# A change to a kernel

A Trainium2 kernel in Tile for eight cores. Each change is traced through the code before it is run; then its result is given, and at the end why.

## The inputs

From the reference program:

~~~python
D_MODEL = 1024
BATCH = 1
SEQ = 256
DEPTH = 1
HEAD_DIM = 64
N_ATTN_HEADS = (D_MODEL // 2) // HEAD_DIM
ATTN_WIDTH = N_ATTN_HEADS * HEAD_DIM
MOBA_BLOCK = 256
MOBA_TOPK = 3
Q_CHUNK = 128
SGU_WIDTH = D_MODEL // 2
N_SGU_GROUPS = 8
SGU_GROUP_DIM = SGU_WIDTH // N_SGU_GROUPS
SGU_CHUNK = 128
D_FF = 4 * D_MODEL
N_MOD = 6
IN_WIDTH = 3 * ATTN_WIDTH + 2 * SGU_WIDTH + 2 * D_MODEL
EPS = 1e-6
kernel_name = "hybrid_moba_gmlp_adaln_block"
_first_inputs = setup_float32
_narrow_inputs = setup_float32
_drawn_inputs = setup_float32
def setup_float32(seed: int = 0) -> dict:
    key = jax.random.key(0)
    ks = jax.random.split(key, 16)
    f32 = jnp.float32
    nrm = lambda k, shape, s: jax.random.normal(k, shape, f32) * s
    return {
        "x": nrm(ks[0], (BATCH, SEQ, D_MODEL), 1.0),
        "c": nrm(ks[1], (BATCH, D_MODEL), 1.0),
        "w_ada": nrm(ks[2], (DEPTH, D_MODEL, N_MOD * D_MODEL), 0.5 * D_MODEL ** -0.5),
        "b_ada": nrm(ks[3], (DEPTH, N_MOD * D_MODEL), 0.01),
        "g_mix": 1.0 + nrm(ks[4], (DEPTH, D_MODEL), 0.01),
        "w_in": nrm(ks[5], (DEPTH, D_MODEL, IN_WIDTH), D_MODEL ** -0.5),
        "w_proj_attn": nrm(ks[6], (DEPTH, ATTN_WIDTH, D_MODEL), ATTN_WIDTH ** -0.5),
        "g_sgu": 1.0 + nrm(ks[7], (DEPTH, SGU_WIDTH), 0.01),
        "w_sgu": nrm(ks[8], (DEPTH, N_SGU_GROUPS, SGU_CHUNK, SGU_CHUNK), SGU_CHUNK ** -0.5),
        "b_sgu": 1.0 + nrm(ks[9], (DEPTH, N_SGU_GROUPS, SGU_CHUNK), 0.01),
        "w_proj_sgu": nrm(ks[10], (DEPTH, SGU_WIDTH, D_MODEL), SGU_WIDTH ** -0.5),
        "w_out": nrm(ks[11], (DEPTH, D_MODEL, D_MODEL), D_MODEL ** -0.5),
        "g_ffn": 1.0 + nrm(ks[12], (DEPTH, D_MODEL), 0.01),
        "w_ff1": nrm(ks[13], (DEPTH, D_MODEL, D_FF), D_MODEL ** -0.5),
        "w_ff2": nrm(ks[14], (DEPTH, D_FF, D_MODEL), D_FF ** -0.5),
        "g_final": 1.0 + nrm(ks[15], (D_MODEL,), 0.01),
    }
def setup_float32(seed=0):
    import zlib
    import numpy as np
    out = dict(_first_inputs(seed))
    spreads = {}
    factors = {'b_ada': 3.749, 'g_mix': 8.0, 'g_sgu': 8.0, 'b_sgu': 8.0, 'g_ffn': 8.0, 'g_final': 5.676}
    for name, (base, spread) in spreads.items():
        noise = np.random.default_rng([zlib.crc32(name.encode()), seed]).standard_normal(out[name].shape)
        drawn = base * np.exp(spread * noise) if base else spread * noise
        out[name] = jnp.asarray(drawn.astype(out[name].dtype))
    for name, factor in factors.items():
        out[name] = (out[name] * factor).astype(out[name].dtype)
    return out
def setup_float32(seed=0):
    out = dict(_narrow_inputs(seed))
    wider = {'g_sgu': 10.09, 'b_sgu': 7.06, 'g_ffn': 6.21, 'g_final': 6.26}
    for name, times in wider.items():
        mean = out[name].mean()
        out[name] = (mean + times * (out[name] - mean)).astype(out[name].dtype)
    return out
def setup_float32(seed=0):
    import zlib
    import numpy as np
    out = dict(_drawn_inputs(seed))
    spreads = {}
    factors = {}
    for name, (base, spread) in spreads.items():
        noise = np.random.default_rng([zlib.crc32(name.encode()), seed]).standard_normal(out[name].shape)
        drawn = base * np.exp(spread * noise) if base else spread * noise
        out[name] = jnp.asarray(drawn.astype(out[name].dtype))
    for name, factor in factors.items():
        out[name] = (out[name] * factor).astype(out[name].dtype)
    return out
def setup_inputs():
    return {k: jnp.asarray(v).astype(jnp.bfloat16) for k, v in setup_float32(0).items()}
~~~

## The kernel

This version passes the check below.

~~~python
from concourse import mybir, bass
bf = mybir.dt.bfloat16
f32 = mybir.dt.float32
ACT = mybir.ActivationFunctionType
OP = mybir.AluOpType
AX = mybir.AxisListType
ALL = ("core_a", "core_b", "hbm")
EPS = 1e-6
def input_shard_spec():
    return {
        "c": (None, ALL),
        "w_ada": (None, ALL, None),
        "w_proj_attn": (None, None, ALL),
        "w_proj_sgu": (None, None, ALL),
        "w_out": (None, None, ALL),
        "g_sgu": (None, ALL),
        "w_sgu": (None, ALL, None, None),
        "b_sgu": (None, ALL, None),
        "w_ff1": (None, None, ALL),
        "w_ff2": (None, ALL, None),
        "g_final": (ALL,),
    }
def kernel(tc, ins, outs):
    nc = tc.nc
    with tc.sbuf_pool(name="sb", bufs=1) as sb, tc.psum_pool(name="ps", bufs=1) as pp, tc.manual_schedule():
        body(tc, nc, sb, pp, ins, outs)
def body(tc, nc, sb, pp, ins, outs):
    def T(name, shape, dt=bf):
        return sb.tile(shape, dt, name=name)
    def P(bank, shape, dt=f32, name=None):
        return pp.tile(shape, dt, tag=f"b{bank}", name=name or f"ps{nc.next_id()}")
    cT = T("cT", [128, 1])
    stk = T("stk", [48, 128])
    stg = [T(f"stg{h}", [8, 128]) for h in "ab"]
    ada0 = T("ada0", [128, 2048])
    ada1 = T("ada1", [128, 4096])
    x = T("x", [128, 2, 1024])
    wa = T("wa", [128, 8, 5, 64])
    wg = T("wg", [128, 2, 8, 128])
    wsg = T("wsg", [128, 128])
    bsg = T("bsg", [1, 128])
    gsg = T("gsg", [128, 1])
    gfb = T("gfb", [128, 128])
    wpa = T("wpa", [128, 4, 128])
    wps = T("wps", [128, 4, 128])
    wo = T("wo", [128, 8, 128])
    wf1 = T("wf1", [128, 8, 512])
    wf2 = T("wf2", [128, 4, 1024])
    e0 = T("e0", [128, 8, 16], f32)
    e0b = T("e0b", [128, 8, 8], f32)
    e0c = T("e0c", [128, 8, 3], f32)
    e0d = T("e0d", [128, 8, 1], f32)
    e1 = T("e1", [128, 8, 2], f32)
    e2o = T("e2o", [128, 4, 256])
    e2s = T("e2s", [128, 4, 256])
    tok = [(0, 64), (64, 128), (128, 256)]
    TW = [64, 64, 128]
    e3 = [T(f"e3{p}", [128, 8, TW[p]]) for p in range(3)]
    e4 = [T(f"e4{p}", [128, 8, TW[p] + 2 * (p == 1)]) for p in range(3)]
    s4 = T("s4", [8, 256])
    parts = [(0, 128), (128, 192), (192, 256)]
    W = [b - a for a, b in parts]
    e5 = [T(f"e5{p}", [128, 8, W[p]]) for p in range(3)]
    e6 = [T(f"e6{p}", [W[p], 8, 128]) for p in range(3)]
    s6 = [T(f"s6{p}", [W[p], 8, 1], f32) for p in range(3)]
    bufs = [e0, e0b, e0c, e0d, e1, e2o, e2s, *e3, *e4, s4, *e5, *e6, *s6]
    d = ins
    w = d["w_in"][0]
    SYNC = mybir.DependencyInfo(mybir.DependencyClass.Sync, mybir.DependencyReason.DATA)
    paced = []
    L = {}
    G = {}
    def load(name, out, in_, lag=4):
        i = nc.sync.dma_start(out=out, in_=in_)
        if lag:
            tc.add_manual_dep(i.ins, paced[-lag].ins.name, SYNC, reason="pace")
        paced.append(i)
        L[name] = i
    nc.scalar.dma_start(out=ada0[:, 0:1024], in_=d["w_ada"][0, :, 0:1024])
    nc.scalar.preload_act_table(ACT.Tanh)
    nc.sync.dma_start(out=cT[:], in_=d["c"][0].rearrange("(p o) -> p o", o=1))
    nc.sync.dma_start(out=ada0[:, 1024:2048], in_=d["w_ada"][0, :, 1024:2048])
    nc.sync.dma_start(out=stk[:], in_=d["b_ada"][0].rearrange("(m p) -> m p", p=128))
    for j in range(2):
        load("x", x[:, j], d["x"][0, j * 128:(j + 1) * 128], lag=0)
    pid = nc.sync.partition_id()
    pid_pe = nc.tensor.partition_id()
    off = {"u": 1536, "vs": 2048, "q": 0, "k": 512, "v": 1024}
    for s, nm in enumerate(("u", "vs", "q", "k", "v")):
        if nm == "v":
            load("wsg", wsg[:], d["w_sgu"][0, 0])
        load(nm, wa[:, :, s, :], w[:, bass.ds(pid * 64 + off[nm], 64)].rearrange("(k p) n -> p k n", p=128), lag=(0, 0, 4, 4, 5)[s])
    for i in range(2):
        for h in range(2):
            load("wg", wg[:, i, 4 * h:4 * h + 4], w[512 * h:512 * h + 512, bass.ds(pid * 128 + 2560 + 1024 * i, 128)].rearrange("(k p) n -> p k n", p=128), lag=5)
    load("wpa", wpa[:], d["w_proj_attn"][0].rearrange("(p j) n -> p j n", j=4), lag=0)
    load("wps", wps[:], d["w_proj_sgu"][0].rearrange("(p j) n -> p j n", j=4), lag=0)
    for i, (a, b) in enumerate(((0, 512), (512, 1536), (1536, 2560), (2560, 3072))):
        if i == 3:
            nc.sync.dma_start(out=gfb[:], in_=d["g_final"][:].partition_broadcast(128))
        load(f"ada{i}", ada1[:, a:b], d["w_ada"][0, :, 2048 + a:2048 + b], lag=0)
    for i in range(2):
        load(f"wo{i}", wo[:, 4 * i:4 * i + 4], d["w_out"][0].rearrange("(p k) n -> p k n", k=8)[:, 4 * i:4 * i + 4], lag=0)
    for i in range(3):
        load(f"wf1{i}", wf1[:, i], d["w_ff1"][0, 128 * i:128 * i + 128], lag=0)
    for i in range(3, 8):
        load(f"wf1{i}", wf1[:, i], d["w_ff1"][0, 128 * i:128 * i + 128], lag=0)
    for i in range(4):
        load(f"wf2{i}", wf2[:, i], d["w_ff2"][0, 128 * i:128 * i + 128], lag=0 if i == 0 else 4)
    load("ada4", ada1[:, 3072:4096], d["w_ada"][0, :, 5120:6144])
    ident = T("ident", [128, 128])
    nc.vector.memset(ident[:], 0.0)
    wz = T("wz", [128, 512])
    nc.vector.memset(wz[:], 0.0)
    cm = T("cm", [128, 128])
    nc.vector.memset(cm[:], 0.0)
    eps = T("eps", [128, 1], f32)
    nc.vector.memset(eps[:], EPS)
    ones = T("ones", [128, 1])
    nc.vector.memset(ones[:], 1.0)
    orow = T("orow", [1, 64])
    nc.vector.memset(orow[:], 1.0)
    mhalf = T("mhalf", [128, 2], f32)
    nc.vector.memset(mhalf[:], -0.5)
    avg8 = T("avg8", [8, 128])
    nc.vector.memset(avg8[:], 1.0 / 1024)
    nc.gpsimd.affine_select(out=ident[:], in_=ident[:], compare_op=OP.not_equal, fill=1.0, base=0,
                            pattern=[[-1, 128]], channel_multiplier=1)
    warm_ps = P(0, [128, 512], name="warm")
    def warm(n, N=512):
        for _ in range(n):
            nc.tensor.matmul(warm_ps[:, 0:N], wz[:, 0:128], wz[:, 0:N], start=True, stop=True)
    with tc.collective(replica_groups=[list(range(8))], shared_outs=[b[:] for b in bufs], sems=len(bufs)) as cc:
        def xchg(buf, src, dst=None, **kw):
            i = [k for k, b in enumerate(bufs) if b is buf][0]
            inc = cc.remote_dma_broadcast_einops(buf[:] if dst is None else dst, src, remote_sem=cc.sems[i], **kw)
            cc.wait_inc(cc.sems[i], inc, acquire=[buf[:]])
        nc.gpsimd.dma_start(out=stg[0][:], in_=d["g_mix"][0].rearrange("(m p) -> m p", p=128))
        nc.gpsimd.dma_start(out=stg[1][:], in_=d["g_ffn"][0].rearrange("(m p) -> m p", p=128))
        nc.gpsimd.dma_start(out=bsg[:], in_=d["b_sgu"][0])
        nc.gpsimd.dma_start(out=gsg[64:128], in_=d["g_sgu"][0].rearrange("(p o) -> p o", o=1))
        cf = T("cf", [128, 1], f32)
        th = T("th", [128, 1], f32)
        ca = T("ca", [128, 1])
        nc.scalar.activation(th[:], cT[:], ACT.Tanh, scale=0.5)
        nc.scalar.preload_act_table(ACT.Sqrt)
        nc.vector.tensor_scalar(cf[:], cT[:], 0.5, None, OP.mult)
        nc.vector.scalar_tensor_tensor(ca[:], th[:], 1.0, cf[:], OP.add, OP.mult)
        id8 = T("id8", [48, 48])
        nc.vector.tensor_scalar(id8[:], ident[0:48, 0:48], 0.125, None, OP.mult)
        nc.vector.tensor_scalar(id8[:, 16:24], ident[0:48, 16:24], 1.0 / 16, None, OP.mult)
        warm(6)
        pm = P(5, [128, 16])
        for j in range(16):
            G[f'pma{j}'] = nc.tensor.matmul(pm[:, j:j + 1], ada0[:, j * 128:(j + 1) * 128], ca[:], start=j == 0, stop=False, skip_group_check=True)
        nc.tensor.matmul(pm[:], stk[:], id8[:, 0:16], start=False, stop=True, skip_group_check=True)
        psT = P(6, [128, 48])
        nc.tensor.matmul(psT[:], stk[:], id8[:], start=True, stop=True)
        m0 = T("m0", [128, 16], f32)
        G['m0'] = nc.vector.tensor_copy(m0[:], pm[:])
        xchg(e0, m0[:], repeat="R p f -> S p R f")
        nc.gpsimd.affine_select(out=cm[:], in_=cm[:], compare_op=OP.is_ge, fill=-1e30, base=0,
                                pattern=[[-1, 128]], channel_multiplier=1)
        junk = T("junk", [128, 2, 1024])
        ss = T("ss", [128, 2, 2], f32)
        sa = T("sa", [128, 2], f32)
        r1 = T("r1", [128, 2], f32)
        st8 = T("st8", [128, 48], f32)
        gm = T("gm", [128, 16], f32)
        nc.vector.memset(ss[:], 0.0)
        psG = P(7, [128, 16], bf)
        nc.scalar.activation(junk[:, 0, 0:512], x[:, 0, 0:512], ACT.Square, scale=1.0 / 32, accum_out=ss[:, 0, 0:1])
        nc.scalar.activation(junk[:, 1], x[:, 1], ACT.Square, scale=1.0 / 32, accum_out=ss[:, 0, 1:2])
        mod1 = T("mod1", [128, 16], f32)
        A1 = T("A1", [128, 8], f32)
        nc.vector.scalar_tensor_tensor(junk[:, 0, 512:1024], x[:, 0, 512:1024], 1.0 / 1024, x[:, 0, 512:1024], OP.mult, OP.mult, accum_out=ss[:, 1, 0:1])
        nc.vector.tensor_copy(st8[:], psT[:])
        xb = [P(1, [128, 3, 256], bf), P(2, [128, 3, 256], bf), P(3, [128, 2, 256], bf)]
        xT = [xb[0][:, 0], xb[0][:, 1], xb[0][:, 2], xb[1][:, 0], xb[2][:, 0], xb[2][:, 1], xb[1][:, 1], xb[1][:, 2]]
        korder = (0, 1, 3, 2, 4, 6, 5, 7)
        for j in range(2):
            for k in (0, 1, 2, 3, 6, 4, 5, 7):
                nc.tensor.transpose(xT[k][:, j * 128:(j + 1) * 128], x[:, j, k * 128:(k + 1) * 128], ident[:])
            if j == 0:
                for h in range(2):
                    nc.tensor.transpose(psG[:, 8 * h:8 * h + 8], stg[h][:], ident[0:8, 0:8])
        nc.vector.tensor_reduce(mod1[:], e0[:].rearrange("p r m -> p m r"), AX.X, OP.add)
        nc.vector.tensor_copy(gm[:], psG[:])
        nc.vector.scalar_tensor_tensor(A1[:], mod1[:, 8:16], 1.0, gm[:, 0:8], OP.add, OP.mult)
        hT = T("hT", [128, 8, 258])
        nc.gpsimd.tensor_copy(hT[:, :, 256], mod1[:, 0:8])
        warm(1, 256)
        r1h = T("r1h", [128, 2])
        r1b = T("r1b", [128, 256], f32)
        pr1 = P(6, [128, 2, 128])
        nc.vector.scalar_tensor_tensor(sa[:], ss[:, 0], EPS, ss[:, 1], OP.add, OP.add)
        nc.scalar.activation(sa[:], sa[:], ACT.Sqrt)
        for i, k in enumerate((0, 1, 2, 4, 5)):
            if i == 2:
                nc.vector.reciprocal(r1[:], sa[:])
                nc.gpsimd.tensor_copy(r1h[:], r1[:])
            nc.vector.tensor_scalar(hT[:, k, 0:256], xT[k], A1[:, k:k + 1], None, OP.mult)
        for k in (3, 6, 7):
            nc.scalar.activation(hT[:, k, 0:256], xT[k], ACT.Copy, scale=A1[:, k:k + 1])
        nc.scalar.preload_act_table(ACT.Gelu_apprx_tanh)
        dgg = T("dgg", [128, 64])
        gsf = T("gsf", [128, 1], f32)
        nc.gpsimd.tensor_copy(gsf[64:128], gsg[64:128])
        nc.gpsimd.tensor_scalar(dgg[64:128], ident[64:128, 64:128], gsf[64:128], None, OP.mult)
        wsm = T("wsm", [128, 128])
        nc.gpsimd.affine_select(out=wsm[:], in_=wsg[:], compare_op=OP.is_ge, fill=0.0, base=0,
                                pattern=[[-1, 128]], channel_multiplier=1)
        puv = P(5, [128, 257])
        pqk = P(7, [128, 257])
        pw = P(6, [128, 128], bf)
        def proj(acc, s0, s1, i):
            nc.tensor.matmul(acc[:], wa[:, korder[i], s0:s1, :].rearrange("p a b -> p (a b)"), hT[:, korder[i], 0:acc.shape[1]], start=i == 0, stop=i == 7, skip_group_check=True)
        guv = T("guv", [128, 256])
        uT = guv[0:64]
        vsT = guv[64:128]
        buv = T("buv", [128, 1], f32)
        zuv = T("zuv", [128, 256], f32)
        sq1 = T("sq1", [128, 256])
        qT = T("qT", [64, 256])
        kT = T("kT", [64, 256])
        bqh = T("bqh", [64, 1])
        wcT = T("wcT", [128, 128])
        for i in range(8):
            proj(puv, 0, 2, i)
            if i == 3:
                for j in range(2):
                    nc.tensor.matmul(pr1[:, j], r1h[:, j:j + 1].to_broadcast([128, 128]), ident[:], start=True, stop=True)
                nc.vector.tensor_copy(r1b[:], pr1[:].rearrange("p a b -> p (a b)"))
        nc.vector.tensor_copy(buv[:], puv[:, 256:257])
        nc.vector.tensor_tensor(zuv[:], puv[:, 0:256], r1b[:], OP.mult)
        nc.scalar.activation(guv[:], zuv[:], ACT.Gelu_apprx_tanh, bias=buv[:])
        S = [P(3, [128, 128]), P(2, [128, 256])]
        nc.tensor.matmul(S[1][:, 128:256], ident[:], cm[:], start=True, stop=False, skip_group_check=True)
        nc.tensor.matmul(S[0][:], ident[:], cm[:], start=True, stop=False, skip_group_check=True)
        for i in range(8):
            proj(pqk, 2, 4, i)
        nc.tensor.transpose(pw[:], wsm[:], ident[:])
        nc.scalar.preload_act_table_set("exp_and_others")
        nc.vector.tensor_tensor(kT[:], pqk[64:128, 0:256], r1b[64:128], OP.mult)
        for j in (1, 0):
            qs = slice(j * 128, (j + 1) * 128)
            nc.vector.scalar_tensor_tensor(qT[:, qs], pqk[0:64, qs], 0.125, r1b[0:64, qs], OP.mult, OP.mult)
            if j:
                nc.vector.tensor_scalar(bqh[:], pqk[0:64, 256:257], 0.125, None, OP.mult)
        G['sq1'] = nc.gpsimd.tensor_tensor(sq1[64:128], vsT[:], vsT[:], OP.mult)
        pvs = P(4, [128, 2])
        pvt = P(5, [128, 2, 64])
        vss = T("vss", [128, 2], f32)
        for j in range(2):
            nc.tensor.matmul(pvs[:, j:j + 1], sq1[64:128, j * 128:(j + 1) * 128], ones[64:128], start=True, stop=True)
        G['vss'] = nc.vector.tensor_scalar(vss[:], pvs[:], 1.0 / 512, EPS / 8, OP.mult, OP.add)
        xchg(e1, vss[:], repeat="R p f -> S p R f")
        nc.tensor.matmul(S[1][:], qT[:, 128:256], kT[:], start=False, stop=False, skip_group_check=True)
        nc.tensor.matmul(S[1][:], bqh[:].to_broadcast([64, 128]), kT[:], start=False, stop=True, skip_group_check=True)
        nc.tensor.matmul(S[0][:], bqh[:].to_broadcast([64, 128]), kT[:, 0:128], start=False, stop=False, skip_group_check=True)
        nc.tensor.matmul(S[0][:], qT[:, 0:128], kT[:, 0:128], start=False, stop=True, skip_group_check=True)
        for j in range(2):
            nc.tensor.matmul(pvt[:, j], vsT[:, j * 128:(j + 1) * 128], dgg[64:128], start=True, stop=True)
        nm = T("nm", [128, 2], f32)
        sm = T("sm", [128, 2], f32)
        Pr = T("Pr", [128, 384])
        sl = [slice(0, 128), slice(128, 384)]
        for j in (1, 0):
            nc.vector.tensor_reduce(nm[:, j:j + 1], S[j][:], AX.X, OP.max, negate=True)
            nc.scalar.activation(Pr[:, sl[j]], S[j][:], ACT.Exp, bias=nm[:, j:j + 1], accum_out=sm[:, j:j + 1])
        pv = P(7, [128, 2, 64])
        pbv = P(1, [128, 64])
        for k in range(8):
            nc.tensor.matmul(pbv[:], hT[:, k, 256:257].to_broadcast([128, 128]), wa[:, k, 4, :], start=k == 0, stop=k == 7)
        for j in range(2):
            for k in range(8):
                nc.tensor.matmul(pv[:, j], hT[:, k, j * 128:(j + 1) * 128], wa[:, k, 4, :], start=k == 0, stop=k == 7)
        vsum = T("vsum", [128, 2], f32)
        rv = T("rv", [128, 2], f32)
        vn = T("vn", [128, 2, 64])
        v = T("v", [128, 2, 64])
        bvb = T("bvb", [128, 64], f32)
        ri = T("ri", [128, 2])
        nc.vector.tensor_copy(bvb[:], pbv[:])
        nc.vector.tensor_reduce(vsum[:], e1[:].rearrange("p r j -> p j r"), AX.X, OP.add)
        nc.gpsimd.tensor_tensor(rv[:], vsum[:], mhalf[:], OP.pow)
        for j in range(2):
            nc.vector.scalar_tensor_tensor(v[:, j], pv[:, j], r1[:, j:j + 1], bvb[:], OP.mult, OP.add)
        with nc.allow_low_precision("row scale"):
            nc.vector.reciprocal(ri[:], sm[:])
        pg = [P(1, [128, 257]), P(4, [128, 257])]
        zg = T("zg", [128, 2, 256], f32)
        bg = T("bg", [128, 2], f32)
        tg = [T(f"tg{i}", [128, 256], f32) for i in range(2)]
        def gate(i, lo, hi):
            for k in range(lo, hi):
                nc.tensor.matmul(pg[i][:], wg[:, i, k], hT[:, k, 0:257], start=k == 0, stop=k == 7)
        def gact(i):
            nc.vector.tensor_scalar(bg[:, i:i + 1], pg[i][:, 256:257], 0.5, None, OP.mult)
            nc.vector.tensor_tensor(zg[:, i], pg[i][:, 0:256], r1b[:], OP.mult)
            nc.scalar.activation(tg[i][:], zg[:, i], ACT.Tanh, scale=0.5, bias=bg[:, i:i + 1])
        pPT = [P(3, [128, 128], bf), P(2, [128, 256], bf)]
        PT = [T(f"PT{j}", [128, 128 + 128 * j]) for j in range(2)]
        pz = P(6, [64, 2, 128])
        for j in range(2):
            nc.tensor.transpose(pPT[1][:, j * 128:(j + 1) * 128], Pr[:, (j + 1) * 128:(j + 2) * 128], ident[:])
        nc.tensor.transpose(pPT[0][:], Pr[:, 0:128], ident[:])
        nc.scalar.copy(PT[1][:], pPT[1][:])
        nc.vector.tensor_copy(PT[0][:], pPT[0][:])
        G['wcT'] = nc.vector.tensor_copy(wcT[:], pw[:])
        for j in range(2):
            nc.scalar.activation(vn[:, j], pvt[:, j], ACT.Copy, scale=rv[:, j:j + 1])
        po = P(7, [64, 256])
        pd = P(4, [64, 256])
        for j in range(2):
            nc.tensor.matmul(pd[:, j * 128:(j + 1) * 128], ri[:, j:j + 1].to_broadcast([128, 64]), ident[:], start=True, stop=True)
        rd = T("rd", [64, 256], f32)
        nc.vector.tensor_copy(rd[:], pd[:])
        nc.tensor.matmul(po[:, 128:256], v[:, 0], PT[1][:, 0:128], start=True, stop=False)
        nc.tensor.matmul(po[:, 128:256], v[:, 1], PT[1][:, 128:256], start=False, stop=True)
        nc.tensor.matmul(po[:, 0:128], v[:, 0], PT[0][:], start=True, stop=True)
        nc.tensor.matmul(pz[:], orow[:], bsg[:].unsqueeze(1).to_broadcast([1, 2, 128]), start=True, stop=False, skip_group_check=True)
        for j in range(2):
            nc.tensor.matmul(pz[:, j], vn[:, j], wcT[:], start=False, stop=j == 1, skip_group_check=True)
        oT = T("oT", [64, 256])
        G['oT'] = nc.vector.tensor_tensor(oT[:], po[:], rd[:], OP.mult)
        xchg(e2o, oT[:], repeat="R (p j) t -> S (R p) j t", sizes={"j": 4})
        gate(0, 0, 8)
        gate(1, 0, 8)
        sT = T("sT", [64, 256])
        G['sT'] = nc.vector.tensor_tensor(sT[:], pz[:].rearrange("p a b -> p (a b)"), uT[:], OP.mult)
        xchg(e2s, sT[:], repeat="R (p j) t -> S (R p) j t", sizes={"j": 4})
        gact(0)
        mc = T("mc", [128, 8, 3], f32)
        nc.vector.tensor_scalar(mc[:, :, 2], gm[:, 8:16], 0.125, None, OP.mult)
        nc.vector.tensor_scalar(bg[:, 1:2], pg[1][:, 256:257], 0.5, None, OP.mult)
        for hs in (slice(0, 128), slice(128, 256)):
            nc.vector.tensor_tensor(zg[:, 1, hs], pg[1][:, hs], r1b[:, hs], OP.mult)
            nc.scalar.activation(tg[1][:, hs], zg[:, 1, hs], ACT.Tanh, scale=0.5, bias=bg[:, 1:2])
        ya = P(2, [128, 256])
        ys = [P(3, [128, 128]), P(6, [128, 128])]
        ta = [T(f"ta{h}", [128, 128], f32) for h in "ab"]
        tb = [T(f"tb{p}", [128, TW[p]], f32) for p in range(3)]
        mg = [T(f"mg{p}", [128, TW[p]]) for p in range(3)]
        for j in range(4):
            nc.tensor.matmul(ya[:], wpa[:, j], e2o[:, j], start=j == 0, stop=j == 3)
        for h in range(2):
            for j in range(4):
                nc.tensor.matmul(ys[h][:], wps[:, j], e2s[:, j, h * 128:(h + 1) * 128], start=j == 0, stop=j == 3)
        pm1 = P(5, [128, 3, 8])
        for j in range(24):
            G[f'pm1{j}'] = nc.tensor.matmul(pm1[:, j // 8, j % 8:j % 8 + 1], ada1[:, j * 128:(j + 1) * 128], ca[:], start=True, stop=True)
        mb = T("mb", [128, 8], f32)
        stv = st8[:, 16:48].rearrange("p (m k) -> p m k", k=8)
        nc.scalar.preload_act_table_set("natural_log_exp_and_others")
        pxo = P(7, [128, 2, 128], bf)
        for j in range(2):
            nc.tensor.transpose(pxo[:, j], x[:, j, bass.ds(pid_pe * 128, 128)], ident[:])
        xoT = T("xoT", [128, 256], f32)
        nc.scalar.copy(xoT[:], pxo[:].rearrange("p a b -> p (a b)"))
        own = T("own", [128, 3], f32)
        g1A = T("g1A", [128, 1], f32)
        A2 = T("A2", [128, 1], f32)
        xoA = T("xoA", [128, 256], f32)
        Dg = T("Dg", [128, 128])
        def latemod():
            nc.vector.tensor_reduce(own[:], e0c[:].rearrange("p r m -> p m r"), AX.X, OP.add)
            nc.scalar.activation(A2[:], own[:, 1:2], ACT.Identity, bias=own[:, 2:3], scale=own[:, 2:3])
            G['g1A'] = nc.scalar.activation(g1A[:], own[:, 0:1], ACT.Copy, scale=A2[:])
            nc.scalar.activation(xoA[:, 0:128], xoT[:, 0:128], ACT.Copy, scale=A2[:])
            nc.scalar.activation(xoA[:, 128:256], xoT[:, 128:256], ACT.Copy, scale=A2[:])
        def lo(p):
            return slice(tok[p][0] - p // 2 * 128, tok[p][1] - p // 2 * 128)
        def taf(h):
            hs = slice(h * 128, (h + 1) * 128)
            nc.vector.scalar_tensor_tensor(ta[h][:], tg[0][:, hs], 1.0, ya[:, hs], OP.add, OP.mult)
        def tbf(p):
            nc.vector.scalar_tensor_tensor(tb[p][:], tg[1][:, slice(*tok[p])], 1.0, ys[p // 2][:, lo(p)], OP.add, OP.mult)
        def mgf(p):
            G[f'mg{p}'] = nc.vector.tensor_tensor(mg[p][:], ta[p // 2][:, lo(p)], tb[p][:], OP.add)
            xchg(e3[p], mg[p][:], repeat="R (p k) t -> S (R p) k t", sizes={"k": 8})
        taf(0)
        tbf(0)
        tbf(1)
        mgf(0)
        mgf(1)
        nc.vector.scalar_tensor_tensor(mc[:, :, 0], pm1[:, 0], 0.5, stv[:, 0], OP.mult, OP.add)
        nc.vector.tensor_tensor(mc[:, :, 1], pm1[:, 2], stv[:, 2], OP.add)
        xchg(e0c, mc[:], rearrange="R p S f -> S p R f")
        taf(1)
        tbf(2)
        mgf(2)
        nc.vector.tensor_tensor(mb[:], pm1[:, 1], stv[:, 1], OP.add)
        xchg(e0b, mb[:], repeat="R p f -> S p R f")
        latemod()
        warm(6)
        sh2f = T("sh2f", [128, 8], f32)
        nc.vector.tensor_reduce(sh2f[:], e0b[:].rearrange("p r m -> p m r"), AX.X, OP.add)
        nc.scalar.copy(e4[1][:, :, 64], sh2f[:])
        x2 = [T(f"x2{h}", [128, 128], f32) for h in "ab"]
        x2g = [T(f"x2g{p}", [128, TW[p]]) for p in range(3)]
        sq2 = [T(f"sq2{h}", [128, 128]) for h in "ab"]
        ssr = T("ssr", [1, 256])
        pss = P(6, [1, 256])
        px2 = [P(5, [128, 64]), P(3, [128, 64]), P(7, [128, 128])]
        for p in range(3):
            for k in range(8):
                nc.tensor.matmul(px2[p][:], wo[:, k], e3[p][:, k], start=k == 0, stop=k == 7)
            G[f'x2g{p}'] = nc.vector.scalar_tensor_tensor(x2g[p][:], px2[p][:], g1A[:], xoA[:, tok[p][0]:tok[p][1]], OP.mult, OP.add)
            xchg(e4[p], x2g[p][:], dst=e4[p][:, :, 0:TW[p]], repeat="R p t -> S p R t")
            nc.vector.scalar_tensor_tensor(x2[p // 2][:, lo(p)], px2[p][:], own[:, 0:1], xoT[:, slice(*tok[p])], OP.mult, OP.add)
        lnb = T("lnb", [128, 256], f32)
        rb = T("rb", [128, 256], f32)
        b1 = T("b1", [128, 4], f32)
        aT = [T(f"aT{h}", [128, 4, 128]) for h in "ab"]
        prb = P(7, [128, 256])
        fbank = [[P(1, [128, 2, 129]), P(2, [128, 2, 129])], [P(3, [128, 2, 128]), P(4, [128, 2, 128])]]
        z = T("z", [128, 8, 128])
        rl = T("rl", [128, 8, 128])
        fcol = [(0, 64), (64, 129), (0, 128)]
        def ff1(p, k0, k1):
            f = fbank[p // 2]
            for k in range(k0, k1):
                for m in range(4):
                    nc.tensor.matmul(f[m // 2][:, m % 2, fcol[p][0]:fcol[p][1]], wf1[:, k, m * 128:(m + 1) * 128], e4[p][:, k, 0:fcol[p][1] - fcol[p][0]],
                                     start=k == 0 and m % 2 == 0 and p != 1, stop=k == 7 and m % 2 == 1 and p != 0, skip_group_check=True)
        XG = [P(0, [128, 128]), P(5, [64, 128])]
        xhi = T("xhi", [128, 2, 128])
        def residual(p):
            nc.tensor.matmul(XG[p][:], xhi[:].rearrange("p a b -> p (a b)")[:, parts[p][0]:parts[p][1]], ident[:], start=True, stop=False)
        for h in range(2):
            nc.scalar.activation(sq2[h][:], x2[h][:], ACT.Square)
            if h == 0:
                nc.scalar.copy(xhi[:, h], x2[h][:])
        for a in ((0, 0, 4), 'ss0', 'ss1'):
            if a == "res":
                residual(0)
            elif a in ("ss0", "ss1"):
                h = int(a[2])
                G[f'pss{h}'] = nc.tensor.matmul(pss[:, h * 128:(h + 1) * 128], ones[:], sq2[h][:], start=True, stop=True)
            else:
                ff1(*a)
        G['ssr'] = nc.scalar.copy(ssr[:], pss[:])
        for i, nm in (('vs', 'pma11'), ('wpa', 'sq1'), ('ada3', 'oT'), ('wf12', 'mg2'), ('wf14', 'x2g0'), ('wf16', 'x2g2'), ('wf20', 'pss1')):
            tc.add_manual_dep(L[i].ins, G[nm].ins.name, SYNC, reason="exchange first")
        xchg(s4, ssr[:], repeat="R p t -> S (R p) t")
        nc.gpsimd.tensor_copy(xhi[:, 1], x2[1][:])
        def bcast():
            nc.tensor.matmul(prb[:], avg8[:], s4[:], start=True, stop=True)
            nc.scalar.activation(lnb[:], prb[:], ACT.Ln, bias=eps[:])
            nc.scalar.activation(rb[:], lnb[:], ACT.Exp, scale=-0.5)
        def act(h):
            for m in range(5):
                if m < 4:
                    nc.vector.tensor_tensor(z[:, 4 * h + m], fbank[h][m // 2][:, m % 2, 0:128], rb[:, h * 128:(h + 1) * 128], OP.mult)
                    if m % 2:
                        nc.scalar.activation(rl[:, 4 * h + m], z[:, 4 * h + m], ACT.Relu, bias=b1[:, m:m + 1])
                        nc.gpsimd.tensor_tensor(aT[h][:, m], rl[:, 4 * h + m], rl[:, 4 * h + m], OP.mult)
                if m > 0 and m % 2:
                    q = 4 * h + m - 1
                    nc.vector.tensor_scalar(rl[:, q], z[:, q], b1[:, m - 1:m], 0.0, OP.add, OP.max)
                    nc.scalar.activation(aT[h][:, m - 1], rl[:, q], ACT.Square)
        for a in ((1, 0, 4), (0, 4, 6), (1, 4, 6), (2, 0, 2), 'bc', (2, 2, 3), (0, 6, 8), (1, 6, 8)):
            bcast() if a == "bc" else residual(0) if a == "res" else ff1(*a)
        for m in range(2):
            nc.scalar.copy(b1[:, 2 * m:2 * m + 2], fbank[0][m][:, :, 128])
        pm2 = P(2, [128, 8])
        md = T("md", [128, 8, 1], f32)
        gate2 = T("gate2", [128, 1], f32)
        for a in ((2, 3, 8), 'res'):
            residual(0) if a == "res" else ff1(*a)
        act(0)
        act(1)
        py = [[P(6, [128, 4, 128]), P(7, [128, 4, 128])], [P(1, [128, 4, 64]), P(3, [128, 4, 64])]]
        yo = [T(f"yo{p}", [128, 8, W[p]]) for p in range(3)]
        for k in range(4):
            for c in range(8):
                nc.tensor.matmul(py[0][c // 4][:, c % 4], wf2[:, k, c * 128:(c + 1) * 128], aT[0][:, k], start=k == 0 and c % 4 == 0, stop=k == 3 and c % 4 == 3, skip_group_check=True)
        for j in range(8):
            nc.tensor.matmul(pm2[:, j:j + 1], ada1[:, 3072 + j * 128:3072 + (j + 1) * 128], ca[:], start=True, stop=True)
        nc.vector.tensor_tensor(md[:, :, 0], pm2[:], stv[:, 3], OP.add)
        xchg(e0d, md[:], rearrange="R p S f -> S p R f")
        nc.vector.tensor_copy(yo[0][:, 0:4], py[0][0][:])
        nc.scalar.copy(yo[0][:, 4:8], py[0][1][:])
        xchg(e5[0], yo[0][:], rearrange="R p S t -> S p R t")
        py.append([P(2, [128, 4, 64]), P(4, [128, 2, 64]), P(6, [128, 1, 64]), P(7, [128, 1, 64])])
        for p in (1, 2):
            for c in range(8):
                for k in range(4):
                    o = py[p][c // 4][:, c % 4] if c < 4 or p == 1 else py[2][1][:, c - 4] if c < 6 else py[2][c - 4][:, 0]
                    nc.tensor.matmul(o, wf2[:, k, c * 128:(c + 1) * 128], aT[1][:, k, (p - 1) * 64:p * 64], start=k == 0, stop=k == 3)
            if p == 1:
                nc.vector.tensor_copy(yo[1][:, 0:4], py[1][0][:])
                nc.scalar.copy(yo[1][:, 4:8], py[1][1][:])
                nc.vector.tensor_reduce(gate2[:], e0d[:].rearrange("p r m -> p m r"), AX.X, OP.add)
                nc.vector.tensor_scalar(Dg[:], ident[:], gate2[:], None, OP.mult)
            else:
                nc.vector.tensor_copy(yo[2][:, 0:4], py[2][0][:])
                nc.scalar.copy(yo[2][:, 4:6], py[2][1][:])
                nc.vector.tensor_copy(yo[2][:, 6:7], py[2][2][:])
                nc.scalar.copy(yo[2][:, 7:8], py[2][3][:])
            xchg(e5[p], yo[p][:], rearrange="R p S t -> S p R t")
        m6 = [T(f"m6{p}", [W[p], 128]) for p in range(3)]
        m6s = [T(f"m6s{p}", [W[p], 1], f32) for p in range(3)]
        sq3 = [T(f"sq3{p}", [W[p], 128]) for p in range(3)]
        fs = [T(f"fs{p}", [W[p], 1], f32) for p in range(3)]
        rf = [T(f"rf{p}", [W[p], 1], f32) for p in range(3)]
        ot = [T(f"ot{p}", [W[p], 1024]) for p in range(3)]
        def total(p):
            nc.vector.tensor_reduce(fs[p][:], s6[p][:].rearrange("p r j -> p j r"), AX.X, OP.add)
        def norm(p):
            nc.scalar.activation(rf[p][:], fs[p][:], ACT.Ln, bias=eps[0:W[p]], scale=1.0 / 1024)
            nc.scalar.activation(rf[p][:], rf[p][:], ACT.Exp, scale=-0.5)
        XG.append(P(3, [64, 128]))
        for p in range(3):
            if p:
                residual(p)
            for r in range(8):
                nc.tensor.matmul(XG[p][:], e5[p][:, r], Dg[:], start=False, stop=r == 7)
            nc.scalar.activation(sq3[p][:], XG[p][:], ACT.Square, accum_out=m6s[p][:])
            nc.vector.tensor_tensor(m6[p][:], XG[p][:], gfb[0:W[p]], OP.mult)
            xchg(s6[p], m6s[p][:], repeat="R p j -> S p R j")
            xchg(e6[p], m6[p][:], repeat="R p n -> S p R n")
            if p == 1:
                total(0)
        def scale(p):
            nc.vector.tensor_scalar(ot[p][:], e6[p][:].rearrange("p r n -> p (r n)"), rf[p][:], None, OP.mult)
        norm(0)
        total(1)
        norm(1)
        scale(0)
        total(2)
        norm(2)
        scale(1)
        scale(2)
    for p in range(3):
        (nc.sync if p != 1 else nc.scalar).dma_start(out=outs[0][0, parts[p][0]:parts[p][1], :], in_=ot[p][:])
~~~

## The check

Each version is built for the chip and then run in the instruction-level simulator with its race detector on. The run must end, and the outputs must be finite and agree with the reference within bounds. A version can fail by a data race, a semaphore race, a deadlock, NaN or inf, wrong values, a read of memory that it has not written, or a refusal by the build. The simulator fills memory that was never written with NaN and refuses most reads of bytes that still belong to an earlier tile. Tile gives a tile its slot at its first write; tiles of one tag take their slots in the order in which the code first writes them, while other ready work may be reordered; a deadlock over slots is found when the kernel is built.

## Change 1, to the kernel above

~~~diff
--- before.py
+++ after.py
@@ -95,16 +95,14 @@
             load("wg", wg[:, i, 4 * h:4 * h + 4], w[512 * h:512 * h + 512, bass.ds(pid * 128 + 2560 + 1024 * i, 128)].rearrange("(k p) n -> p k n", p=128), lag=5)
     load("wpa", wpa[:], d["w_proj_attn"][0].rearrange("(p j) n -> p j n", j=4), lag=0)
     load("wps", wps[:], d["w_proj_sgu"][0].rearrange("(p j) n -> p j n", j=4), lag=0)
-    for i, (a, b) in enumerate(((0, 512), (512, 1536), (1536, 2560), (2560, 3072))):
-        if i == 3:
-            nc.sync.dma_start(out=gfb[:], in_=d["g_final"][:].partition_broadcast(128))
-        load(f"ada{i}", ada1[:, a:b], d["w_ada"][0, :, 2048 + a:2048 + b], lag=0)
+    for i, (a, b) in enumerate(((0, 512), (512, 1024), (2048, 3072), (1024, 1536), (1536, 2048))):
+        load(f"adm{i}", ada1[:, a:b], d["w_ada"][0, :, 2048 + a:2048 + b], lag=0)
     for i in range(2):
         load(f"wo{i}", wo[:, 4 * i:4 * i + 4], d["w_out"][0].rearrange("(p k) n -> p k n", k=8)[:, 4 * i:4 * i + 4], lag=0)
-    for i in range(3):
+    for i in range(8):
         load(f"wf1{i}", wf1[:, i], d["w_ff1"][0, 128 * i:128 * i + 128], lag=0)
-    for i in range(3, 8):
-        load(f"wf1{i}", wf1[:, i], d["w_ff1"][0, 128 * i:128 * i + 128], lag=0)
+        if i == 0:
+            nc.sync.dma_start(out=gfb[:], in_=d["g_final"][:].partition_broadcast(128))
     for i in range(4):
         load(f"wf2{i}", wf2[:, i], d["w_ff2"][0, 128 * i:128 * i + 128], lag=0 if i == 0 else 4)
     load("ada4", ada1[:, 3072:4096], d["w_ada"][0, :, 5120:6144])
@@ -248,8 +246,8 @@
             if j:
                 nc.vector.tensor_scalar(bqh[:], pqk[0:64, 256:257], 0.125, None, OP.mult)
         G['sq1'] = nc.gpsimd.tensor_tensor(sq1[64:128], vsT[:], vsT[:], OP.mult)
-        pvs = P(4, [128, 2])
-        pvt = P(5, [128, 2, 64])
+        pvs = P(5, [128, 2])
+        pvt = P(4, [128, 2, 64])
         vss = T("vss", [128, 2], f32)
         for j in range(2):
             nc.tensor.matmul(pvs[:, j:j + 1], sq1[64:128, j * 128:(j + 1) * 128], ones[64:128], start=True, stop=True)
@@ -268,27 +266,7 @@
         for j in (1, 0):
             nc.vector.tensor_reduce(nm[:, j:j + 1], S[j][:], AX.X, OP.max, negate=True)
             nc.scalar.activation(Pr[:, sl[j]], S[j][:], ACT.Exp, bias=nm[:, j:j + 1], accum_out=sm[:, j:j + 1])
-        pv = P(7, [128, 2, 64])
-        pbv = P(1, [128, 64])
-        for k in range(8):
-            nc.tensor.matmul(pbv[:], hT[:, k, 256:257].to_broadcast([128, 128]), wa[:, k, 4, :], start=k == 0, stop=k == 7)
-        for j in range(2):
-            for k in range(8):
-                nc.tensor.matmul(pv[:, j], hT[:, k, j * 128:(j + 1) * 128], wa[:, k, 4, :], start=k == 0, stop=k == 7)
-        vsum = T("vsum", [128, 2], f32)
-        rv = T("rv", [128, 2], f32)
-        vn = T("vn", [128, 2, 64])
-        v = T("v", [128, 2, 64])
-        bvb = T("bvb", [128, 64], f32)
-        ri = T("ri", [128, 2])
-        nc.vector.tensor_copy(bvb[:], pbv[:])
-        nc.vector.tensor_reduce(vsum[:], e1[:].rearrange("p r j -> p j r"), AX.X, OP.add)
-        nc.gpsimd.tensor_tensor(rv[:], vsum[:], mhalf[:], OP.pow)
-        for j in range(2):
-            nc.vector.scalar_tensor_tensor(v[:, j], pv[:, j], r1[:, j:j + 1], bvb[:], OP.mult, OP.add)
-        with nc.allow_low_precision("row scale"):
-            nc.vector.reciprocal(ri[:], sm[:])
-        pg = [P(1, [128, 257]), P(4, [128, 257])]
+        pg = [P(1, [128, 257]), P(0, [128, 257])]
         zg = T("zg", [128, 2, 256], f32)
         bg = T("bg", [128, 2], f32)
         tg = [T(f"tg{i}", [128, 256], f32) for i in range(2)]
@@ -299,19 +277,41 @@
             nc.vector.tensor_scalar(bg[:, i:i + 1], pg[i][:, 256:257], 0.5, None, OP.mult)
             nc.vector.tensor_tensor(zg[:, i], pg[i][:, 0:256], r1b[:], OP.mult)
             nc.scalar.activation(tg[i][:], zg[:, i], ACT.Tanh, scale=0.5, bias=bg[:, i:i + 1])
+        pv = P(7, [128, 2, 64])
+        pbv = P(5, [128, 64])
+        for k in range(8):
+            nc.tensor.matmul(pbv[:], hT[:, k, 256:257].to_broadcast([128, 128]), wa[:, k, 4, :], start=k == 0, stop=k == 7)
+        for j in range(2):
+            for k in range(8):
+                nc.tensor.matmul(pv[:, j], hT[:, k, j * 128:(j + 1) * 128], wa[:, k, 4, :], start=k == 0, stop=k == 7)
+        gate(0, 0, 2)
+        vsum = T("vsum", [128, 2], f32)
+        rv = T("rv", [128, 2], f32)
+        vn = T("vn", [128, 2, 64])
+        v = T("v", [128, 2, 64])
+        bvb = T("bvb", [128, 64], f32)
+        ri = T("ri", [128, 2])
+        nc.vector.tensor_copy(bvb[:], pbv[:])
+        nc.vector.tensor_reduce(vsum[:], e1[:].rearrange("p r j -> p j r"), AX.X, OP.add)
+        nc.gpsimd.tensor_tensor(rv[:], vsum[:], mhalf[:], OP.pow)
+        for j in range(2):
+            nc.vector.scalar_tensor_tensor(v[:, j], pv[:, j], r1[:, j:j + 1], bvb[:], OP.mult, OP.add)
+        with nc.allow_low_precision("row scale"):
+            nc.vector.reciprocal(ri[:], sm[:])
         pPT = [P(3, [128, 128], bf), P(2, [128, 256], bf)]
         PT = [T(f"PT{j}", [128, 128 + 128 * j]) for j in range(2)]
         pz = P(6, [64, 2, 128])
         for j in range(2):
             nc.tensor.transpose(pPT[1][:, j * 128:(j + 1) * 128], Pr[:, (j + 1) * 128:(j + 2) * 128], ident[:])
         nc.tensor.transpose(pPT[0][:], Pr[:, 0:128], ident[:])
+        gate(0, 2, 4)
         nc.scalar.copy(PT[1][:], pPT[1][:])
         nc.vector.tensor_copy(PT[0][:], pPT[0][:])
         G['wcT'] = nc.vector.tensor_copy(wcT[:], pw[:])
         for j in range(2):
             nc.scalar.activation(vn[:, j], pvt[:, j], ACT.Copy, scale=rv[:, j:j + 1])
         po = P(7, [64, 256])
-        pd = P(4, [64, 256])
+        pd = P(5, [64, 256])
         for j in range(2):
             nc.tensor.matmul(pd[:, j * 128:(j + 1) * 128], ri[:, j:j + 1].to_broadcast([128, 64]), ident[:], start=True, stop=True)
         rd = T("rd", [64, 256], f32)
@@ -325,14 +325,32 @@
         oT = T("oT", [64, 256])
         G['oT'] = nc.vector.tensor_tensor(oT[:], po[:], rd[:], OP.mult)
         xchg(e2o, oT[:], repeat="R (p j) t -> S (R p) j t", sizes={"j": 4})
-        gate(0, 0, 8)
-        gate(1, 0, 8)
+        gate(0, 4, 8)
+        pxo = P(7, [128, 2, 128], bf)
+        for j in range(2):
+            nc.tensor.transpose(pxo[:, j], x[:, j, bass.ds(pid_pe * 128, 128)], ident[:])
+        gate(1, 0, 2)
+        pm1 = P(5, [128, 3, 8])
+        def mod(m):
+            for j in range(8):
+                c = (8 * m + j) * 128
+                G[f'pm1{8 * m + j}'] = nc.tensor.matmul(pm1[:, m, j:j + 1], ada1[:, c:c + 128], ca[:], start=True, stop=True)
+        mod(0)
+        mod(2)
+        gate(1, 2, 8)
+        xoT = T("xoT", [128, 256], f32)
+        nc.scalar.copy(xoT[:], pxo[:].rearrange("p a b -> p (a b)"))
         sT = T("sT", [64, 256])
         G['sT'] = nc.vector.tensor_tensor(sT[:], pz[:].rearrange("p a b -> p (a b)"), uT[:], OP.mult)
         xchg(e2s, sT[:], repeat="R (p j) t -> S (R p) j t", sizes={"j": 4})
+        mb = T("mb", [128, 8], f32)
+        mc = T("mc", [128, 8, 3], f32)
+        stv = st8[:, 16:48].rearrange("p (m k) -> p m k", k=8)
+        nc.vector.tensor_scalar(mc[:, :, 2], gm[:, 8:16], 0.125, None, OP.mult)
         gact(0)
-        mc = T("mc", [128, 8, 3], f32)
-        nc.vector.tensor_scalar(mc[:, :, 2], gm[:, 8:16], 0.125, None, OP.mult)
+        nc.vector.scalar_tensor_tensor(mc[:, :, 0], pm1[:, 0], 0.5, stv[:, 0], OP.mult, OP.add)
+        nc.vector.tensor_tensor(mc[:, :, 1], pm1[:, 2], stv[:, 2], OP.add)
+        xchg(e0c, mc[:], rearrange="R p S f -> S p R f")
         nc.vector.tensor_scalar(bg[:, 1:2], pg[1][:, 256:257], 0.5, None, OP.mult)
         for hs in (slice(0, 128), slice(128, 256)):
             nc.vector.tensor_tensor(zg[:, 1, hs], pg[1][:, hs], r1b[:, hs], OP.mult)
@@ -347,17 +365,8 @@
         for h in range(2):
             for j in range(4):
                 nc.tensor.matmul(ys[h][:], wps[:, j], e2s[:, j, h * 128:(h + 1) * 128], start=j == 0, stop=j == 3)
-        pm1 = P(5, [128, 3, 8])
-        for j in range(24):
-            G[f'pm1{j}'] = nc.tensor.matmul(pm1[:, j // 8, j % 8:j % 8 + 1], ada1[:, j * 128:(j + 1) * 128], ca[:], start=True, stop=True)
-        mb = T("mb", [128, 8], f32)
-        stv = st8[:, 16:48].rearrange("p (m k) -> p m k", k=8)
+        mod(1)
         nc.scalar.preload_act_table_set("natural_log_exp_and_others")
-        pxo = P(7, [128, 2, 128], bf)
-        for j in range(2):
-            nc.tensor.transpose(pxo[:, j], x[:, j, bass.ds(pid_pe * 128, 128)], ident[:])
-        xoT = T("xoT", [128, 256], f32)
-        nc.scalar.copy(xoT[:], pxo[:].rearrange("p a b -> p (a b)"))
         own = T("own", [128, 3], f32)
         g1A = T("g1A", [128, 1], f32)
         A2 = T("A2", [128, 1], f32)
@@ -365,8 +374,8 @@
         Dg = T("Dg", [128, 128])
         def latemod():
             nc.vector.tensor_reduce(own[:], e0c[:].rearrange("p r m -> p m r"), AX.X, OP.add)
-            nc.scalar.activation(A2[:], own[:, 1:2], ACT.Identity, bias=own[:, 2:3], scale=own[:, 2:3])
-            G['g1A'] = nc.scalar.activation(g1A[:], own[:, 0:1], ACT.Copy, scale=A2[:])
+            nc.vector.scalar_tensor_tensor(A2[:], own[:, 1:2], 1.0, own[:, 2:3], OP.add, OP.mult)
+            G['g1A'] = nc.vector.tensor_scalar(g1A[:], own[:, 0:1], A2[:], None, OP.mult)
             nc.scalar.activation(xoA[:, 0:128], xoT[:, 0:128], ACT.Copy, scale=A2[:])
             nc.scalar.activation(xoA[:, 128:256], xoT[:, 128:256], ACT.Copy, scale=A2[:])
         def lo(p):
@@ -384,19 +393,14 @@
         tbf(1)
         mgf(0)
         mgf(1)
-        nc.vector.scalar_tensor_tensor(mc[:, :, 0], pm1[:, 0], 0.5, stv[:, 0], OP.mult, OP.add)
-        nc.vector.tensor_tensor(mc[:, :, 1], pm1[:, 2], stv[:, 2], OP.add)
-        xchg(e0c, mc[:], rearrange="R p S f -> S p R f")
         taf(1)
         tbf(2)
+        latemod()
         mgf(2)
         nc.vector.tensor_tensor(mb[:], pm1[:, 1], stv[:, 1], OP.add)
         xchg(e0b, mb[:], repeat="R p f -> S p R f")
-        latemod()
         warm(6)
         sh2f = T("sh2f", [128, 8], f32)
-        nc.vector.tensor_reduce(sh2f[:], e0b[:].rearrange("p r m -> p m r"), AX.X, OP.add)
-        nc.scalar.copy(e4[1][:, :, 64], sh2f[:])
         x2 = [T(f"x2{h}", [128, 128], f32) for h in "ab"]
         x2g = [T(f"x2g{p}", [128, TW[p]]) for p in range(3)]
         sq2 = [T(f"sq2{h}", [128, 128]) for h in "ab"]
@@ -409,6 +413,9 @@
             G[f'x2g{p}'] = nc.vector.scalar_tensor_tensor(x2g[p][:], px2[p][:], g1A[:], xoA[:, tok[p][0]:tok[p][1]], OP.mult, OP.add)
             xchg(e4[p], x2g[p][:], dst=e4[p][:, :, 0:TW[p]], repeat="R p t -> S p R t")
             nc.vector.scalar_tensor_tensor(x2[p // 2][:, lo(p)], px2[p][:], own[:, 0:1], xoT[:, slice(*tok[p])], OP.mult, OP.add)
+            if p == 1:
+                nc.vector.tensor_reduce(sh2f[:], e0b[:].rearrange("p r m -> p m r"), AX.X, OP.add)
+                nc.scalar.copy(e4[1][:, :, 64], sh2f[:])
         lnb = T("lnb", [128, 256], f32)
         rb = T("rb", [128, 256], f32)
         b1 = T("b1", [128, 4], f32)
@@ -432,7 +439,7 @@
             nc.scalar.activation(sq2[h][:], x2[h][:], ACT.Square)
             if h == 0:
                 nc.scalar.copy(xhi[:, h], x2[h][:])
-        for a in ((0, 0, 4), 'ss0', 'ss1'):
+        for a in ((0, 0, 2), (1, 0, 2), (0, 2, 3), (1, 2, 3), 'ss0', 'ss1'):
             if a == "res":
                 residual(0)
             elif a in ("ss0", "ss1"):
@@ -441,7 +448,7 @@
             else:
                 ff1(*a)
         G['ssr'] = nc.scalar.copy(ssr[:], pss[:])
-        for i, nm in (('vs', 'pma11'), ('wpa', 'sq1'), ('ada3', 'oT'), ('wf12', 'mg2'), ('wf14', 'x2g0'), ('wf16', 'x2g2'), ('wf20', 'pss1')):
+        for i, nm in (('vs', 'pma11'), ('wpa', 'sq1'), ('adm4', 'oT'), ('wf11', 'mg2'), ('wf12', 'x2g0'), ('wf15', 'x2g2'), ('wf20', 'pss1')):
             tc.add_manual_dep(L[i].ins, G[nm].ins.name, SYNC, reason="exchange first")
         xchg(s4, ssr[:], repeat="R p t -> S (R p) t")
         nc.gpsimd.tensor_copy(xhi[:, 1], x2[1][:])
@@ -460,14 +467,14 @@
                     q = 4 * h + m - 1
                     nc.vector.tensor_scalar(rl[:, q], z[:, q], b1[:, m - 1:m], 0.0, OP.add, OP.max)
                     nc.scalar.activation(aT[h][:, m - 1], rl[:, q], ACT.Square)
-        for a in ((1, 0, 4), (0, 4, 6), (1, 4, 6), (2, 0, 2), 'bc', (2, 2, 3), (0, 6, 8), (1, 6, 8)):
+        for a in ((2, 0, 3), (0, 3, 4), (1, 3, 4), (0, 4, 5), (1, 4, 5), 'bc', (0, 5, 6), (1, 5, 6), (2, 3, 4), (0, 6, 8), (1, 6, 8)):
             bcast() if a == "bc" else residual(0) if a == "res" else ff1(*a)
         for m in range(2):
             nc.scalar.copy(b1[:, 2 * m:2 * m + 2], fbank[0][m][:, :, 128])
         pm2 = P(2, [128, 8])
         md = T("md", [128, 8, 1], f32)
         gate2 = T("gate2", [128, 1], f32)
-        for a in ((2, 3, 8), 'res'):
+        for a in ((2, 4, 8), 'res'):
             residual(0) if a == "res" else ff1(*a)
         act(0)
         act(1)
~~~

### Trace

1. The hunks, in order.
 - Loads: `ada0..3` become `adm0..4` with column ranges (0,512), (512,1024), (2048,3072), (1024,1536), (1536,2048). The `gfb` load moves behind `wf10`.
 - `pvs` goes from bank 4 to 5, `pvt` from 5 to 4.
 - `pg` goes from banks 1, 4 to 1, 0.
 - The v block moves below the gate definitions, and `pbv` goes from bank 1 to 5. `gate(0)` is split 0-2, 2-4, 4-8. `pd` goes from 4 to 5.
 - `pxo` (bank 7), `pm1` (bank 5), `mod`, `xoT`, `mc` and the `e0c` exchange move earlier, and `gate(1)` is split 0-2, 2-8.
 - `A2` and `g1A` move to the Vector engine. `latemod()` goes before `mgf(2)`.
 - `sh2f` and the copy into `e4[1][:, :, 64]` move inside the p loop.
 - The `ff1` order and the pacing keys change.

2. Loads. The ranges are 512+512+1024+512+512 = 3072 columns, tiling 0:3072 exactly. `mod(0)` reads 0:1024 (adm0, adm1), `mod(2)` reads 2048:3072 (adm2), `mod(1)` reads 1024:2048 (adm3, adm4). All bytes have a writer.

3. Can the pacing edges form a cycle? The sync queue holds `adm4` until `oT`, and `oT` needs nothing behind `adm4`. `wf11` waits for `mg2`, which now needs `latemod`, hence `e0c`, hence `mod(0)` and `mod(2)`, hence adm0-2, all ahead of it. `wf12` waits for `x2g0`, which needs `wo0` and `wo1`, also ahead. `wf20` waits for `pss1`. On the PE queue `pss1` follows `ff1` with k up to 2, so it needs `wf12`, not `wf20`. Every key in the new list exists in `L` and `G`, `adm4` included. No cycle here.

4. Bank 5 is now written in the order `pm, puv, pvs, pbv, pd, pm1, px2[0], XG[1]`. `puv` is last read by `zuv`, before `pvs`. `vss` reads `pvs` before `pbv`; `bvb` reads `pbv` before `pd`; `rd` reads `pd` before `pm1`. The last read of `pm1` is `mb`, before the `wo` matmuls write `px2[0]`. Each release precedes the next first write.

5. Banks 7, 4 and 1. Bank 7 runs `psG, pqk, pv, po, pxo, px2[2], prb`. `oT` reads `po` before the `pxo` transposes, and `xoT` reads `pxo` before `px2[2]`. Bank 4 runs `pvt`, then `fbank[1][1]`; `vn` reads `pvt` long before `ff1(2, ...)`. Bank 1 runs `xb[0]`, `pg[0]`, `fbank[0][0]`. Splitting `gate(0)` keeps `start=k == 0` at k=0 only, and matmuls between its pieces go to banks 2, 3, 5, 6 and 7, so no other group clears its bits. These close.

6. Bank 0. The tenants are `warm_ps = P(0, [128, 512], name="warm")`, now `pg[1]` via `P(0, [128, 257])`, and later `XG[0]`. The pool has `bufs=1`, so tag `b0` has one slot. `warm_ps` is one tile, written by every `warm` call: `warm(6)` before `pm`, `warm(1, 256)`, and the `warm(6)` after `xchg(e0b, ...)`. Before the change the next tenant was `XG[0]`, first written by `residual(0)` after that last `warm(6)`.

7. Does `pg[1]` now come before the last use of `warm_ps`? Its first write is k=0 of `gate(1, 0, 2)`, between the `pxo` transposes and `mod(0)`. The final `warm(6)` is far below, after the `ya`, `ys` and `mod(1)` matmuls. A slot is freed after all accessors of its tile, so `gate(1, 0, 2)` waits for those six matmuls. They are TensorE instructions too, and follow it in code order.

8. Can the six matmuls run first? Their input is `wz` (memset early) and their output `warm_ps`; no data edge ties them to `pg[1]`. A scheduler free to pull ready work forward could emit them before the gate and free the slot. But the body runs inside `tc.manual_schedule()`, whose name indicates that each engine keeps the written order. The Trainium skill's TensorE page has MATMULs start and complete in program order, with only LDWEIGHTS pulled ahead, so the chip offers no escape either. Under the written order, PE waits at `gate(1, 0, 2)` for instructions behind itself: a slot cycle, found by the build. The exact behaviour of `manual_schedule` is not printed, which leaves some doubt.

9. Early modulation. `mc` column 2 comes from `gm`, and columns 0 and 1 from `pm1[:, 0]` and `pm1[:, 2]`, all written before `xchg(e0c, ...)`. `mod(1)` later uses `start=True` in the bank holding them. By the Trainium skill's PSUM page that clears bits, not data. Vector reads of `pm1` and the later matmuls share one tensor, so Tile serializes the bank. `stv` views `st8`, written early.

10. `latemod`. The old `A2` was own1*own2 + own2; the new one is (own1 + 1)*own2, the same value. All operands are fp32 in SBUF, and the `[128, 1]` pointer scalars are legal on Vector. The `e0c` send comes before any wait on `e0c` in every core, so the earlier reduce adds no cross-core cycle.

11. Column 64 of `e4[1]`. The exchange writes `dst=e4[p][:, :, 0:TW[p]]`, columns 0:64, and the Scalar copy writes column 64. Is the copy late for `ff1(1, 0, 2)`, which reads 65 columns? That call follows the p loop and depends on the copy as a reader of those bytes. The acquire of `e4[1]` may hold the copy, but peers send without needing their own copy. No race or cycle.

12. `ff1` coverage. p=0 covers 0-2, 2-3, 3-4, 4-5, 5-6, 6-8; p=1 the same; p=2 covers 0-3, 3-4, 4-8. Each is 0..8 once. `ff1(0, 0, 2)` issues the starts before `ff1(1, 0, 2)`, so columns 64:129 find clear bits and overwrite. `fbank[1][0]` on bank 3 follows the reads of `px2[1]`. The sums are unchanged.

13. Weighing. Exchanges, loads, accumulation and the other banks close. The one open item is bank 0: `pg[1]` needs the slot of `warm_ps` while a later PE instruction still writes `warm_ps`. With PE kept in written order this stops the build on every schedule, and nothing else would be met before it. The forecast is a slot deadlock; a pass is possible only if the six warm matmuls are moved ahead of the gate.

Verdict before the run: it deadlocks (chance of passing: 33 in 100).

### Result

The version deadlocked.

~~~text
concourse.bass_interp.DeadlockException: Deadlock detected!
Tile ps401_402 (needed by I-493, InstMatmult from kernel.py::275) is waiting for a slot of tag 'b0' of pool 'ps' (bufs=1); all of that tag's slots are held by warm_206.
If the tiles on a line above must be live at the same time, raise bufs= for their tag or give some of them another tag.
Core 0, ins I-175, InstDMACopy from kernel.py::74 deadlocked waiting for instruction I-596, InstTensorTensor from kernel.py::389 to complete in instruction I-175
Core 0, ins I-176, InstDMACopy from kernel.py::74 deadlocked waiting for instruction I-633, InstTensorScalarPtr from kernel.py::413 to complete in instruction I-176
Core 0, ins I-176, InstDMACopy from kernel.py::74 deadlocked waiting for instruction I-175, InstDMACopy from kernel.py::74 to start in instruction I-176
Core 0, ins I-177, InstDMACopy from kernel.py::74 deadlocked waiting for instruction I-176, InstDMACopy from kernel.py::74 to start in instruction I-177
Core 0, ins I-179, InstDMACopy from kernel.py::74 deadlocked waiting for instruction I-659, InstTensorScalarPtr from kernel.py::413 to complete in instruction I-179
Core 0, ins I-182, InstDMACopy from kernel.py::74 deadlocked waiting for instruction I-713, InstMatmult from concourse/kern
~~~

## Trying a fix

Steps 7 and 8 found it: `ps401_402`, needed by matmul I-493 of kernel.py::275, is `pg[1]`, and `warm_206` is `warm_ps`, holding the only slot of `b0`. `pg[1]` needs a bank idle until `fbank[1][1]`: bank 4, free once `vn` has read `pvt`.

~~~diff
--- before.py
+++ after.py
@@ -267,5 +267,5 @@
             nc.vector.tensor_reduce(nm[:, j:j + 1], S[j][:], AX.X, OP.max, negate=True)
             nc.scalar.activation(Pr[:, sl[j]], S[j][:], ACT.Exp, bias=nm[:, j:j + 1], accum_out=sm[:, j:j + 1])
-        pg = [P(1, [128, 257]), P(0, [128, 257])]
+        pg = [P(1, [128, 257]), P(4, [128, 257])]
         zg = T("zg", [128, 2, 256], f32)
         bg = T("bg", [128, 2], f32)
~~~

Bank 4 then runs `pvt`, `pg[1]`, `fbank[1][1]`. Both `vn` reads precede the `pz` matmuls, which precede `gate(1, 0, 2)`; the last `zg` read precedes `ff1(2, 0, 3)`. Bank 0 returns to `warm_ps`, then `XG[0]`. No tile grows, since 257 fp32 fit one bank. The remaining risk is a second fault hidden behind the stop, in the earlier `e0c` exchange or the late column 64 copy; the recount of their order shows none. Chance of passing: 87 in 100.

The patched version passed the check.

The run confirms that the slot cycle is gone and that nothing behind it fails the check; the patched version was not run on a chip. The patch cures the fault and gives up only bank 0 for `pg[1]`. The forecast's list for bank 4 leaves out the later `P(4, [128, 2, 64])`, which changes nothing.

## Why change 1 failed

A tile's first write waits until every access of the tile that holds its slot is done. Where an engine keeps the written order, an access that stands behind that write can never happen. The slot rule comes from the message and the stated check, the written order from `tc.manual_schedule()`. Before the change `pg[1]` was on bank 4, and bank 0 passed from `warm_ps` to `XG[0]` only after the last `warm(6)`.

On a chip. The build stops while the instructions are being ordered, so no program exists and nothing reaches a chip.

The trace in hindsight. The forecast was right. Steps 6 to 8 decided it: bank 0's tenants, the late `warm(6)`, and the gate's place ahead of it. Step 8 inferred the effect of `manual_schedule`, whose code is not printed; the deadlock agrees with its reading that the six matmuls are not moved ahead.

The patched version bears out the weighing in step 13, that bank 0 was the one open item.

Step 5's lists for banks 7, 4 and 1 stop short of the later `py` tiles, such as `P(4, [128, 2, 64])` on bank 4; nothing turns on that.

To carry over. When a tile moves to another tag under a manual schedule, list every access of the tile whose slot it will take, late warm-up matmuls included. Check that none of them stands behind the new tile's first write on the same engine, or depends on that write by way of another engine.
